# A change to a kernel

A Trainium2 kernel in raw Bass. Each change is traced through the code before it is run; then its result is given, and at the end why.

## The inputs

From the reference program:

~~~python
D_MODEL = 1024
BATCH = 1
SEQ = 256
DEPTH = 2
CHUNK = 64
N_A_LAYERS = max(1, DEPTH // 2)
N_B_LAYERS = DEPTH - N_A_LAYERS
GLA_HEADS = 4
GLA_DK = D_MODEL // 2 // GLA_HEADS
GLA_DV = D_MODEL // GLA_HEADS
GLA_GATE_RANK = 16
GLA_GATE_TAU = 16.0
GLA_HK = GLA_HEADS * GLA_DK
GLA_HV = GLA_HEADS * GLA_DV
GLA_IN = 2 * GLA_HK + 2 * GLA_HV + GLA_GATE_RANK
DIFF_HEADS = 8
DIFF_DH = D_MODEL // (2 * DIFF_HEADS)
DIFF_DV = 2 * DIFF_DH
DIFF_QK = DIFF_HEADS * DIFF_DH
Q_BLOCK = 128
REL_BUCKETS = 32
REL_MAX_DIST = 128
MOE_GROUPS = 4
MOE_EXPERTS_PER_GROUP = 4
MOE_EXPERTS = MOE_GROUPS * MOE_EXPERTS_PER_GROUP
MOE_TOPK = 2
MOE_FF = D_MODEL // 2
DEEPNORM_ALPHA = (2.0 * DEPTH) ** 0.25
DEEPNORM_BETA = (8.0 * DEPTH) ** -0.25
LN_EPS = 1e-5
NEG_INF = -1e30
D_CONV = 256
CONV_GROUPS = 4
CONV_WIDTH = 3
D_GMLP = 256
GMLP_HEADS = 4
GMLP_HEAD_DIM = D_GMLP // GMLP_HEADS
GMLP_CHUNK = 128
HEAD_DIM = 64
NSA_HEADS = 8
NSA_KV_HEADS = 2
NSA_GROUP = NSA_HEADS // NSA_KV_HEADS
def setup_inputs(seed=0):
    out = dict(first_inputs(seed))
    for name, value in second_inputs(seed + 1).items():
        if name != "x":
            out[name + "_2"] = value
    return out
def setup_inputs(seed=0):
    import zlib
    import numpy as np
    out = dict(_drawn_inputs(seed))
    spreads = {}
    factors = {'b_lam_k1': 8.0, 'b_lam_q2': 8.0, 'b_g_sub': 3.939, 'ck_b1_2': 2.935}
    for name, (base, spread) in spreads.items():
        noise = np.random.default_rng([zlib.crc32(name.encode()), seed]).standard_normal(out[name].shape)
        drawn = base * np.exp(spread * noise) if base else spread * noise
        out[name] = jnp.asarray(drawn.astype(out[name].dtype))
    for name, factor in factors.items():
        out[name] = (out[name] * factor).astype(out[name].dtype)
    return out
~~~

## The kernel

This version passes the check below. Parts that the changes do not touch are left out, as marked.

~~~python
import concourse.bass as bass
from concourse import mybir
from contextlib import ExitStack, contextmanager
import math
D = 1024
FF = 2816
CAP = 128
ALPHA = 4.0 ** 0.25
EPS = 1e-5
NEG = -1e30
C_ID, C_J, C_M, C_CAUS, C_VIS, C_TRI, C_OH, C_SEL, C_CADD, C_CMUL, C_I4, C_ONE = (
    0, 128, 256, 384, 512, 640, 768, 1152, 1154, 1186, 1218, 1222)
C_LT = 1224
C_ALL1 = 1352
C_IOTA = 1480
C_OWN = 1608
C_N = 1616
# ... lines 18 to 49 left out
    def then_inc(self, sem, by):
        return self
def nothing(*a, **k):
    return Nothing()
class Lane:
# ... lines 55 to 58 left out
    def wait_ge(self, sem, value):
        if self.e is not None and self.met.get(sem, 0) < value:
            self.met[sem] = value
            self.e.wait_ge(sem, value)
# ... lines 63 to 100 left out
def build(nc, A, cst_d, out):
# ... lines 102 to 112 left out
    def at_(name, shape, dt, off):
        return nc.alloc_sbuf_tensor_at(name, shape, dt, offset=off)
# ... lines 115 to 118 left out
    NR, NS = 7, 4
# ... lines 120 to 124 left out
    BIG = 45056
    big_o = take(BIG)
    sh_o = take(8192)
    gb_o = take(8192)
    B_o = take(8192)
# ... lines 130 to 133 left out
    X = at_("X", [128, 2, 1024], f32, X_o)
    Y = at_("Y", [128, 2, 1024], f32, Y_o)
    XTh = at_("XTh", [128, 8, 256], f32r, XT_o)
    XTl = at_("XTl", [128, 8, 256], f32r, XT_o + 8192)
    hTh = at_("hTh", [128, 22, 256], f32r, big_o)
    hTl = at_("hTl", [128, 22, 256], f32r, big_o + 22528)
    sg = at_("sg", [128, 2, 512], f32, sh_o)
    hd = at_("hd", [128, 2, 512], f32, sh_o + 4096)
    gb = at_("gb", [128, 2, 1024], f32, gb_o)
    cst = at_("cst", [128, C_N], f32, cst_o)
# ... lines 144 to 148 left out
    class Area:
        def __init__(self, suffix=""):
            self.o, self.suffix = big_o, suffix
        def __call__(self, name, shape):
# ... lines 153 to 157 left out
            assert self.o <= big_o + BIG, (name, self.o - big_o)
# ... lines 159 to 173 left out
    comb = small("comb", [128, 2, 16])
# ... lines 175 to 178 left out
    rank = small("rank", [128, 3, 4])
    rest = small("rest", [128, 2, 4])
    gm = small("gm", [128, 2, 4])
    cw_ = small("cwt", [128, 16])
    flag = small("flag", [1, 1], i32)
    fmax = small("fmax", [1, 1])
    cw = small("cw", [128, 2, 3])
    gbs = small("gbs", [128, 4])
# ... lines 187 to 193 stand in the diff
        return ctx.enter_context(nc.semaphore(name))
    unit_used = semaphore("unit_used")
    pe_done = semaphore("pe_done")
    act_done = semaphore("act_done")
    dve_done = semaphore("dve_done")
# ... lines 199 to 203 left out
    landed = {n: semaphore(f"landed_{n}") for n in (
        "x0", "x1", "x", "cst", "rel", "lam", "gs", "w2", "bg", "gn", "line", "H", "gb", "rw", "pein", "mx", "out")}
    count, point, final = {}, {}, {}
    def tick(sem, *name, by=1):
        count[sem] = count.get(sem, 0) + by
        if name:
            point[name] = (sem, count[sem])
        return by
    def on(*name):
        return final.get(name, (None, 0)) if not final else final[name]
    def own(sem):
        return (sem, count.get(sem, 0))
    where, tenant, held, turn = {}, {}, set(), [0]
    def bank(pe, *name, hold=False):
        for _ in range(8):
            b = turn[0] % 8
            turn[0] += 1
            if b not in held:
                break
        else:
            raise RuntimeError("no bank")
        if b in tenant:
            pe.wait_ge(*on("free", *tenant[b]))
        tenant[b] = name
        where[name] = b
        if hold:
            held.add(b)
        return b
    def free(sem, *name):
        point[("free", *name)] = own(sem)
# ... lines 234 to 269 left out
        for hf in range(2):
# ... lines 271 to 317 left out
    def round_units(act, upto):
        while rounded[0] < min(upto + 1, NU):
# ... lines 320 to 322 left out
            if i >= NS:
                act.wait_ge(*on("used", i - NS))
            act.activation(Whi[:, i % NS, 0:m * n], raw[:, i % NR, 0:m * n], ACT.Copy).then_inc(
                w_rounded, tick(w_rounded, "rounded", i))
            rounded[0] += 1
    def rest_units(dve, upto):
        while rested[0] < min(upto + 1, NU):
            i = rested[0]
            _, m, n, _, _ = units[i]
            h = Whi[:, i % NS, 0:m * n]
            if i not in pool_units:
                dve.wait_ge(*on("rounded", i))
                dve.tensor_tensor(Wlo[:, i % NR, 0:m * n], raw[:, i % NR, 0:m * n], h.bitcast(f32),
                                  ALU.subtract).then_inc(w_rest, tick(w_rest, "rest", i))
            rested[0] += 1
    def rest_unit_pool(pool, i):
        if i < NU:
            _, m, n, _, _ = units[i]
            pool.wait_ge(*on("rounded", i))
            pool.tensor_tensor(Wlo[:, i % NR, 0:m * n], raw[:, i % NR, 0:m * n],
                               Whi[:, i % NS, 0:m * n].bitcast(f32),
                               ALU.subtract).then_inc(w_rest_pool, tick(w_rest_pool, "rest", i))
# ... lines 345 to 382 left out
    def job_act(act, name, evac, nt=2, skew=False, hold=0, after=False):
# ... lines 384 to 397 left out
    def job_dve(dve, name, evac, nt=2, skew=False, hold=0, after=False):
        gs_ = groups(name, skew, hold)
        for z, group in enumerate(gs_):
            rest_units(dve, group[-1])
            for t in range(nt):
                if t == 0:
                    yield z - 0.5
                if z == len(gs_) - 1 and evac:
                    evac(t, where[(name, t)])
            ahead = not hold or z < len(gs_) - 1
            if ahead and not after:
                rest_units(dve, group[-1] + NS)
            yield z
            if ahead and after:
                rest_units(dve, group[-1] + NS)
# ... lines 413 to 451 left out
    def turn_pe(pe, name, blocks):
# ... lines 453 to 455 left out
        x.then_inc(pe_done, tick(pe_done, *name))
    def turned(name, n):
        return PS[where[name]][:, 0:n * 128].rearrange("p (k n) -> p k n", n=128)
    def split_act(act, name, dst, src):
        act.wait_ge(*on(*name))
        act.activation(dst, src, ACT.Copy).then_inc(act_done, tick(act_done, "hi", *name))
    def split_dve(dve, name, dst, src, high):
        dve.wait_ge(*on("hi", *name))
        dve.tensor_tensor(dst, src, high.bitcast(f32), ALU.subtract).then_inc(
            dve_done, tick(dve_done, "lo", *name))
        free(dve_done, *name)
    def cols(k0, m, t):
        return slice(None), slice(k0, k0 + m), slice(t * 128, t * 128 + 128)
    xs = at_("xs", [128, 2, 8, 128], f32, Y_o)
    def x_in_act(act, t):
        act.wait_ge(*on("landed", f"x{t}"))
        for g in range(2):
            act.activation(XTh[cols(4 * g, 4, t)], xs[:, t, 4 * g:4 * g + 4, :], ACT.Copy).then_inc(
                act_done, tick(act_done, "hi", "xT", 0, t, g))
    def x_in_dve(dve, t):
        for g in range(2):
            c = cols(4 * g, 4, t)
            dve.wait_ge(*on("hi", "xT", 0, t, g))
            dve.tensor_tensor(XTl[c], xs[:, t, 4 * g:4 * g + 4, :], XTh[c].bitcast(f32), ALU.subtract).then_inc(
# ... lines 480 to 488 left out
    def x_turn_dve(dve, v, t):
        for g in range(2):
            n, c = ("xT", v, t, g), cols(4 * g, 4, t)
            split_dve(dve, n, XTl[c], turned(n, 4), XTh[c])
# ... lines 493 to 539 left out
        for hf in range(2):
# ... lines 541 to 550 left out
    def last_unit(v):
        return jobs[BEFORE[v]][-1]
# ... lines 553 to 573 left out
    def second_dve(dve, v):
        x_turn_dve(dve, v, 1)
        rest_units(dve, last_unit(v) + NS)
# ... lines 577 to 591 left out
        for hf in range(2):
# ... lines 593 to 595 left out
    def outer_act(act, v, name, hold=3):
# ... lines 597 to 602 left out
    def outer_dve(dve, v, name, hold=3):
# ... lines 604 to 667 left out
    def ffn_dve(dve, a, l, v, split=True):
# ... lines 669 to 688 left out
        for hf in range(2):
            name = ("fdown", a, l, hf)
            def evac(t, b):
                sum_half_dve(dve, v, t, hf, b, (name, t), product(name, t))
                if (t, hf) != (1, 1):
                    stats_dve(dve, t, hf)
                if hf == 1:
                    sum_done_dve(dve, v, t, split)
# ... lines 697 to 731 left out
    def gla_pe(pe):
# ... lines 733 to 740 left out
        def q_turn():
            pe.wait_ge(*on("landed", "cst"))
            for g in range(2):
# ... lines 744 to 749 left out
                x.then_inc(pe_done, tick(pe_done, "gqT", g))
        def decays():
# ... lines 752 to 757 left out
            x.then_inc(pe_done, tick(pe_done, "dec"))
            for t in range(2):
                b = bank(pe, "after", t)
                pe.matmul(PS[b][:, :], cst[:, C_M:C_M + 128], la[:, t, :], start=True, stop=True).then_inc(
                    pe_done, tick(pe_done, "after", t))
        def update(c):
            t, p0 = c // 2, 64 * (c % 2)
            pr = slice(p0, p0 + 64)
            for g in range(2):
# ... lines 767 to 773 left out
                x.then_inc(pe_done, tick(pe_done, "update", c, g))
        def read(t):
            for g in range(2):
# ... lines 777 to 786 left out
                x.then_inc(pe_done, tick(pe_done, "read", t, g))
        def line():
            b = bank(pe, "line_mm")
            pe.wait_ge(*on("landed", "rel"))
            pe.matmul(PS[b][0:8, 0:384], rel[:, :], cst[0:32, C_OH:C_OH + 384], start=True, stop=True).then_inc(
# ... lines 792 to 795 left out
        def o_ready(pe, k, t):
            if k % 4 == 0:
                pe.wait_ge(*on("lo", "goT", k // 4, t))
# ... lines 799 to 832 left out
    def gla_act(act):
        def evac(name, key, c, func=ACT.Copy, scale=1.0):
            def f(t, b):
                act.wait_ge(*product(name, t))
                act.activation(gP[:, t, c:c + 512], PS[b][:, :], func, scale=scale).then_inc(
                    act_done, tick(act_done, *key, t))
                free(act_done, name, t)
            return f
        def gates():
# ... lines 842 to 847 left out
            for t in range(2):
                act.wait_ge(*own(act_done))
                act.activation(kd[:, t, :], kd[:, t, :], ACT.Ln, bias=cst[:, C_ONE:C_ONE + 1]).then_inc(
                    act_done, tick(act_done, "log1p", t))
        def q_turned():
            for g in range(2):
                act.wait_ge(*on("gqT", g))
                act.activation(gqT[:, 2 * g:2 * g + 2, :],
                               PS[where[("gqT", g)]][:, :].rearrange("p (h n) -> p h n", n=256),
                               ACT.Copy).then_inc(act_done, tick(act_done, "gqTs", g))
# ... lines 858 to 868 left out
        def read(t):
            for g in range(2):
# ... lines 871 to 877 left out
                act.activation(Y[:, t, g * 512:(g + 1) * 512], PS[b][:, :], ACT.Copy).then_inc(
                    act_done, tick(act_done, "go", t, g))
                free(act_done, "read", t, g)
        def line():
            act.wait_ge(*on("line_mm"))
            act.activation(ln[:, :], PS[where[("line_mm",)]][0:8, 0:384], ACT.Copy).then_inc(
# ... lines 884 to 897 left out
        act.activation(lrT[:, :], PS[where[("gla", "lr")]][0:16, 0:256], ACT.Copy).then_inc(
            act_done, tick(act_done, "lrT"))
        free(act_done, "gla", "lr")
        act.wait_ge(*on("landed", "cst"))
        act.activation(idr[:, :], cst[:, C_ID:C_ID + 128], ACT.Copy).then_inc(act_done, tick(act_done))
        act.activation(mkr[:, :], cst[:, C_CAUS:C_CAUS + 128], ACT.Copy).then_inc(act_done, tick(act_done, "mask"))
# ... lines 904 to 927 left out
    def gla_dve(dve):
# ... lines 929 to 935 left out
        def gates():
            for t in range(2):
                dve.wait_ge(*on("log1p", t))
                dve.scalar_tensor_tensor(la[:, t, :], la[:, t, :], 0.0, kd[:, t, :], ALU.min, ALU.subtract).then_inc(
# ... lines 940 to 981 left out
        def out_turn(g, t):
            n, c = ("goT", g, t), cols(4 * g, 4, t)
            split_dve(dve, n, XTl[c], turned(n, 4), XTh[c])
        def run(n):
            return job_dve(dve, ("gla", n), None, after=True)
        x_in_dve(dve, 0)
        rest_units(dve, 3)
        x_in_dve(dve, 1)
        rest_units(dve, 7)
# ... lines 991 to 995 left out
        for z in run("v1"):
            pass
# ... lines 998 to 1030 left out
    def router_act(act, l):
        act.wait_ge(*on("rw", l))
        act.activation(rwh[:, :, :], rw[:, :, :], ACT.Copy).then_inc(act_done, tick(act_done, "router_hi", l))
    def router_dve(dve, l):
# ... lines 1035 to 1040 stand in the diff
        js = jobs[name]
        bs = [bank(pe, name, t, hold=True) for t in range(2)]
        def logits(t):
            for g in range(2):
                pe.wait_ge(*on("lo", "xT", v, t, g))
            first = True
            for k in range(8):
                for a, w in ((XTh, rwh), (XTh, rwl), (XTl, rwh)):
                    x = pe.matmul(PS[b][:, 32 * t:32 * t + 20], a[:, k, t * 128:(t + 1) * 128], w[:, k, :],
                                  start=first, stop=(k == 7 and a is XTl))
                    first = False
            x.then_inc(pe_done, tick(pe_done, "logits_mm", l))
        def gate(u, t):
            use_unit(pe, js[u], t, bs[t], xt_h, xt_l, ready, 0, 7)
        def ranks():
            b = bank(pe, "ranks", l)
            lt, a1 = cst[:, C_LT:C_LT + 128], cst[:, C_ALL1:C_ALL1 + 128]
# ... lines 1058 to 1062 left out
            pe.matmul(PS[b][:, 8:12], a1, oh[:, 1, :], start=False, stop=True).then_inc(
                pe_done, tick(pe_done, "ranks", l))
# ... lines 1065 to 1072 left out
        ranks()
        gate(1, 1)
        held.difference_update(bs)
    def first_gate_pe(pe, P, l):
        b = bank(pe, "first", l)
        for t in range(2):
            pe.wait_ge(*on("silu", l, t))
            x = pe.matmul(PS[b][:, :], Pm[:, t, 0, :], sg[:, t, :], start=t == 0, stop=t == 1)
        x.then_inc(pe_done, tick(pe_done, "first", l))
    def first_gate_act(act, P, l):
        act.wait_ge(*on("first", l))
        act.activation(sg[:, 0, :], PS[where["first", l]][:, :], ACT.Copy).then_inc(
            act_done, tick(act_done, P.name, "sg", 0, 0))
        free(act_done, "first", l)
    def g_(i):
        return gx[:, i, :]
    def gb_(i):
        return bc(gx[:, i, 0:1], (1, 2), (0, 4))
# ... lines 1091 to 1097 stand in the diff
        act.activation(g_(5), g_(5), ACT.Exp).then_inc(act_done, tick(act_done, "top_exp", l))
        round_units(act, js[0] + NS)
        for t in range(2):
            act.wait_ge(*product(name, t))
            act.activation(sg[:, t, :], PS[where[name, t]][:, :], ACT.Silu).then_inc(
                act_done, tick(act_done, "silu", l, t))
            free(act_done, name, t)
    def first_max(dve, dst, src, tmp, mx, *name):
        dve.wait_ge(*own(dve_done))
        dve.tensor_reduce(mx, src, AX.X, ALU.max).then_inc(dve_done, tick(dve_done))
# ... lines 1108 to 1110 left out
        dve.tensor_tensor(tmp, tmp, bc(cst[:, C_I4:C_I4 + 1], (0, 2), (1, 4)), ALU.mult).then_inc(
            dve_done, tick(dve_done))
        dve.wait_ge(*own(dve_done))
        dve.tensor_reduce(gx[:, 7, :], tmp, AX.X, ALU.max).then_inc(dve_done, tick(dve_done))
        dve.wait_ge(*own(dve_done))
# ... lines 1116 to 1122 stand in the diff
        dve.wait_ge(*on("logits_mm", l))
        dve.wait_ge(*on("rw", l))
        dve.tensor_tensor(lg[:, :, :],
                          PS[where[("logits", l)]][:, 0:64].rearrange("p (t n) -> p t n", n=32)[:, :, 0:20],
# ... lines 1127 to 1129 left out
        dve.tensor_tensor(ex, L4, gb_(0), ALU.subtract).then_inc(dve_done, tick(dve_done, "group_gap", l))
# ... lines 1131 to 1136 left out
        dve.tensor_reduce(el, bc(pk_[:, 0, 0:1], (16, 2), (1, 4), (4, 4)), AX.X, ALU.add).then_inc(
# ... lines 1138 to 1140 left out
        dve.tensor_reduce(g_(2), ex, AX.X, ALU.add).then_inc(dve_done, tick(dve_done))
# ... lines 1142 to 1145 left out
        dve.tensor_tensor(g_(5), g_(4), g_(3), ALU.subtract).then_inc(dve_done, tick(dve_done, "top_gap", l))
        dve.wait_ge(*on("ranks", l))
        dve.tensor_copy(rank[:, :, :], PS[where[("ranks", l)]][:, 0:12].rearrange("p (t g) -> p t g", g=4)
                        ).then_inc(dve_done, tick(dve_done))
        free(dve_done, "ranks", l)
        dve.wait_ge(*own(dve_done))
        dve.tensor_scalar(gm[:, :, :], rank[:, 0:2, :], float(CAP), None, ALU.is_lt).then_inc(dve_done, tick(dve_done))
# ... lines 1153 to 1159 stand in the diff
        dve.wait_ge(*on("top_exp", l))
        dve.scalar_tensor_tensor(g_(6), g_(5), 1.0, g_(2), ALU.add, ALU.mult).then_inc(dve_done, tick(dve_done))
        dve.wait_ge(*own(dve_done))
        dve.tensor_scalar(flag[:, :], fmax[:, :], float(CAP), None, ALU.is_gt).then_inc(
# ... lines 1164 to 1173 left out
        dve.tensor_tensor(bc(comb[:, 0, 0:1], (16, 2), (4, 4), (1, 4)), o1b, ohb, ALU.mult).then_inc(
            dve_done, tick(dve_done, "comb", l))
        rest_units(dve, jobs["gate", l, 0, 0][0] + NS)
    class Path:
        def __init__(self, name, pe, act, dve):
# ... lines 1179 to 1185 stand in the diff
        pe.wait_ge(*on(P.name, "P", g))
        for t in range(2):
            pe.transpose(PS[b][:, t * 128:(t + 1) * 128], Pm[:, t, g, :], cst[:, C_ID:C_ID + 128])
        pe.wait_ge(*on("comb", l))
        for t in range(2):
            x = pe.matmul(PS[b][:, 256:260], Pm[:, t, g, :], comb[:, t, 4 * g:4 * g + 4], start=t == 0, stop=t == 1)
        x.then_inc(P.pe, tick(P.pe, P.name, "PT", g))
# ... lines 1193 to 1199 stand in the diff
    def gather_pe(pe, P, g):
        pe.wait_ge(*on(P.name, "P", g))
        for kg in range(2):
            b = bank(pe, P.name, "xg", g, kg)
            for q in range(4):
                k = 4 * kg + q
                for t in range(2):
                    x = pe.matmul(PS[b][:, q * 128:(q + 1) * 128], X[:, t, k * 128:(k + 1) * 128], Pm[:, t, g, :],
                                  start=t == 0, stop=t == 1)
            x.then_inc(P.pe, tick(P.pe, P.name, "xg", g, kg))
    def gather_act(act, P, g, par):
        for kg in range(2):
            n = (P.name, "xg", g, kg)
            act.wait_ge(*on(*n))
            act.activation(XTh[cols(4 * kg, 4, par)], turned(n, 4), ACT.Copy).then_inc(
                P.act, tick(P.act, "hi", *n))
    def gather_dve(dve, P, g, par):
        for kg in range(2):
            n, c = (P.name, "xg", g, kg), cols(4 * kg, 4, par)
            dve.wait_ge(*on("hi", *n))
            dve.tensor_tensor(XTl[c], turned(n, 4), XTh[c].bitcast(f32), ALU.subtract).then_inc(
                P.dve, tick(P.dve, "lo", *n))
            free(P.dve, *n)
    def scatter_pe(pe, P, g, t, hf, yg):
        c = slice(hf * 512, hf * 512 + 512)
        b = bank(pe, P.name, "scat", g, t, hf)
# ... lines 1226 to 1231 stand in the diff
        n = (P.name, "scat", g, t, hf)
        dve.wait_ge(*on(*n))
        dve.wait_ge(*on("y0", l))
        dve.tensor_tensor(Y[:, t, c], Y[:, t, c], PS[where[n]][:, :], ALU.add).then_inc(
            P.dve, tick(P.dve, "added", *n))
        free(P.dve, *n)
    def gate_act(act, P, g, j, b, name, done):
# ... lines 1239 to 1241 left out
        act.activation(sg[:, u, :], PS[b][:, :], ACT.Silu).then_inc(P.act, tick(P.act, P.name, "sg", g, j))
        free(P.act, *name)
    def up_dve(dve, P, g, j, b, name, done):
        u = j % 2
        dve.wait_ge(*on(P.name, "sg", g, j))
        dve.wait_ge(*done)
        dve.wait_ge(*on(P.name, "cw", g))
        dve.scalar_tensor_tensor(hd[:, u, :], sg[:, u, :], cw_[:, 4 * g + j:4 * g + j + 1], PS[b][:, :],
                                 ALU.mult, ALU.mult).then_inc(P.dve, tick(P.dve, P.name, "hd", g, j))
        free(P.dve, *name)
    def h_turn_pe(pe, P, g, j):
# ... lines 1253 to 1255 left out
        for q in range(4):
            x = pe.transpose(PS[b][:, q * 128:(q + 1) * 128], hd[:, u, q * 128:(q + 1) * 128],
                             cst[:, C_ID:C_ID + 128])
        x.then_inc(P.pe, tick(P.pe, *n))
    def h_turn_act(act, P, g, j, dst):
        n = (P.name, "hT", g, j)
        act.wait_ge(*on(*n))
        act.activation(dst, turned(n, 4), ACT.Copy).then_inc(P.act, tick(P.act, "hi", *n))
    def h_turn_dve(dve, P, g, j, dst, high):
        n = (P.name, "hT", g, j)
        dve.wait_ge(*on("hi", *n))
        dve.tensor_tensor(dst, turned(n, 4), high.bitcast(f32), ALU.subtract).then_inc(
            P.dve, tick(P.dve, "lo", *n))
        free(P.dve, *n)
    MAIN = [Path(("moe", l), pe_done, act_done, dve_done) for l in range(2)]
    OVER = [Path(("over", l), *(semaphore(f"over{l}_{e}") for e in ("pe", "act", "dve"))) for l in range(2)]
    over_landed = [semaphore(f"over{l}_landed") for l in range(2)]
    def moe_pool(pool, l, v):
        pool.wait_ge(*on("comb", l))
        for t in range(2):
            pool.tensor_scalar(Y[:, t, :], X[:, t, :], ALPHA, None, ALU.mult).then_inc(
                pool_done, tick(pool_done, "y0", l))
        overflow_pool(pool, l, pool.soon())
    def moe_pe(pe, l, v):
# ... lines 1280 to 1302 stand in the diff
                for z in job_pe(pe, ("gate", l, g, j), xh, xl, ready, 1) if g + j else ():
                    if z == 0 and j > 0:
                        h_turn_pe(pe, P, g, j - 1)
# ... lines 1306 to 1326 stand in the diff
        x_turn_pe(pe, v + 1, 0)
    def moe_act(act, l, v):
# ... lines 1329 to 1363 stand in the diff
            bias_table_act(act)
        round_units(act, last_unit(v + 1) + 2)
        x_turn_act(act, v + 1, 0)
    def moe_dve(dve, l, v):
# ... lines 1368 to 1400 stand in the diff
                            stats_dve(dve, t, 0)
        overflow_dve(dve, l, place)
        for t in range(2):
# ... lines 1404 to 1408 left out
        rest_units(dve, last_unit(v + 1) + 2)
        x_turn_dve(dve, v + 1, 0)
        norm_a_dve(dve, v + 1, 1)
        norm_b_dve(dve, v + 1, 1)
    ohTh = at_("ov_hTh", [128, 16, 128], f32r, big_o)
    ohTl = at_("ov_hTl", [128, 16, 128], f32r, big_o + 8192)
    oraw = at_("ov_raw", [128, 2048], f32, big_o + 16384)
    ohi = at_("ov_hi", [128, 2048], f32r, big_o + 24576)
    olo = at_("ov_lo", [128, 2048], f32r, big_o + 32768)
    oY = at_("ov_Y", [128, 1024], f32, big_o + 40960)
    def over_steps(l):
        for g in range(4):
# ... lines 1421 to 1426 left out
            for hf in range(2):
                for k in range(0, 16, 4):
                    yield ("down", g, hf), v[:, k:k + 4, hf * 512:hf * 512 + 512], k, 16
    def over_before(lane, l, v):
        lane.wait_ge(*on("used", last_unit(v + 1)))
        lane.wait_ge(*on(MAIN[l].name, "scat", 3, 1, 1))
        lane.wait_ge(*on("y0", l))
    def over_behind(lane, l):
        P = OVER[l]
        lane.wait_ge(*on(P.name, "yg", 3, 1))
        lane.wait_ge(*on("added", P.name, "scat", 3, 1, 1))
    V_OF = (1, 3)
    def overflow_pool(pool, l, place):
        P = OVER[l]
# ... lines 1441 to 1451 left out
    def overflow_act(act, l, place):
        P = OVER[l]
        act.wait_ge(*on("flag", l))
        met = dict(act.met)
        with act.taken(flag[0:1, 0:1], f"over{l}_act", place):
            over_before(act, l, V_OF[l])
            for i, (name, v, k, nk) in enumerate(over_steps(l)):
# ... lines 1459 to 1465 left out
                act.activation(ohi[:, :], oraw[:, :], ACT.Copy).then_inc(P.act, tick(P.act, P.name, "ohi", i))
# ... lines 1467 to 1471 left out
                if k + 4 == nk and name[0] == "down":
                    act.wait_ge(*on(P.name, "omm", i))
                    act.wait_ge(*on(P.name, "scat", g - 1, 1, 1) if g else (None, 0))
                    act.activation(oY[:, name[2] * 512:name[2] * 512 + 512],
                                   PS[where[(P.name, "out", *name)]][:, :], ACT.Copy).then_inc(
# ... lines 1477 to 1480 left out
    def overflow_dve(dve, l, place):
        P = OVER[l]
        dve.wait_ge(*on("flag", l))
        met = dict(dve.met)
        with dve.taken(flag[0:1, 0:1], f"over{l}_dve", place):
            over_before(dve, l, V_OF[l])
            for i, (name, v, k, nk) in enumerate(over_steps(l)):
# ... lines 1488 to 1494 left out
                dve.tensor_tensor(olo[:, :], oraw[:, :], ohi[:, :].bitcast(f32), ALU.subtract).then_inc(
# ... lines 1496 to 1510 left out
    def overflow_pe(pe, l, place):
        P = OVER[l]
        pe.wait_ge(*on("flag", l))
        met, kept, t0 = dict(pe.met), dict(tenant), turn[0]
        with pe.taken(flag[0:1, 0:1], f"over{l}_pe", place):
            over_before(pe, l, V_OF[l])
            held.update(where[MAIN[l].name, "scat", 3, t, 1] for t in range(2))
            for i, (name, v, k, nk) in enumerate(over_steps(l)):
                g = name[1]
                if k == 0 and name == ("gate", g, 0):
                    gather_pe(pe, P, g)
                    place_turn_pe(pe, P, l, g)
                    for kg in range(2):
                        pe.wait_ge(*on("lo", P.name, "xg", g, kg))
# ... lines 1525 to 1537 left out
                if k + 4 == nk:
                    held.discard(b)
                    if name[0] == "up":
                        h_turn_pe(pe, P, g, name[2])
                        pe.wait_ge(*on("lo", P.name, "hT", g, name[2]))
# ... lines 1543 to 1564 left out
    def bias_table_pool(pool):
        pool.wait_ge(*on("landed", "line"))
        pool.wait_ge(*on(MAIN[0].name, "hT", 3, 3))
        fetch(pool, "H", dH[:, :, :], bass.AP(hs_d, 0, [[1, 128], [384, 8], [1, 256]]))
    def bias_table_pe(pe):
        for g in range(4):
            b = bank(pe, "bias", g)
            pe.wait_ge(*on("landed", "H"))
            pe.matmul(PS[b][:, :], cst[:, C_J:C_J + 128], dH[:, 2 * g:2 * g + 2, :].rearrange("p h n -> p (h n)"),
                      start=True, stop=True).then_inc(pe_done, tick(pe_done, "bias", g))
    def bias_table_act(act):
        for g in range(4):
            act.wait_ge(*on("bias", g))
            act.activation(dB[:, 2 * g:2 * g + 2, :], PS[where["bias", g]][:, :].rearrange("p (h n) -> p h n", n=256),
                           ACT.Copy).then_inc(act_done, tick(act_done, "bias_copy"))
            free(act_done, "bias", g)
    def diff_pool(pool):
        for j in range(2):
            sv = dss[:, :, 4 * j:4 * j + 4]
            pool.wait_ge(*on("dss", j))
            pool.tensor_tensor(sv, sv, bc(cst[:, C_ONE + 1:C_ONE + 2], (0, 2), (0, 4)), ALU.pow).then_inc(
                pool_done, tick(pool_done, "drr", j))
        norm_pool(pool, 3)
    def diff_pe(pe):
        ready = x_ready(2)
        def trs():
# ... lines 1591 to 1596 left out
            x.then_inc(pe_done, tick(pe_done, "dT", 0, 0))
        def scores(h):
            pe.wait_ge(*on("dTs", 3, h // 4))
            pe.wait_ge(*on("kz"))
            for t in range(2):
# ... lines 1602 to 1606 left out
                x.then_inc(pe_done, tick(pe_done, "score", h, t))
        def flip(h):
# ... lines 1609 to 1614 left out
            x.then_inc(pe_done, tick(pe_done, "flip", h))
        def values(h):
# ... lines 1617 to 1623 left out
            x.then_inc(pe_done, tick(pe_done, "value", h))
# ... lines 1625 to 1628 left out
        def o_ready(pe, k, t):
            if k % 4 == 0:
                pe.wait_ge(*on("lo", "doT", k // 4, t))
# ... lines 1632 to 1668 left out
    def diff_act(act):
        def evac(key, c, scale=1.0):
            name = ("df", *key)
            def f(t, b):
                n = units[jobs[name][0]][2]
                act.wait_ge(*product(name, t))
                act.activation(dP[:, t, c:c + n], PS[b][:, 0:n], ACT.Copy, scale=scale).then_inc(
                    act_done, tick(act_done, "dP", *key, t))
                free(act_done, name, t)
            return f
        def part(m, j):
# ... lines 1680 to 1684 left out
            if m < 2:
                act.activation(dT[:, 4 * m + 2 * j:4 * m + 2 * j + 2, :], src, ACT.Copy, scale=0.125).then_inc(
                    act_done, tick(act_done, "dTs", m, j))
            else:
                for odd in range(2):
                    ps = slice(64 * odd, 64 * odd + 64)
# ... lines 1691 to 1770 left out
    def diff_dve(dve):
        def zeros():
            for odd in range(2):
                ps = slice(64 * (1 - odd), 64 * (1 - odd) + 64)
# ... lines 1775 to 1952 left out
        P, qT, kz = M.P, M.qT, M.kz
# ... lines 1954 to 2132 left out
    def mixer_act(act, l, v):
        M = MX[l]
        P, qT, kz = M.P, M.qT, M.kz
        def evac(n, c, func=ACT.Copy):
            name = ("mx", l, n)
            w = min(units[jobs[name][0]][2], 2560 - c)
            def f(t, b):
                act.wait_ge(*product(name, t))
                act.activation(P[:, t, c:c + w], PS[b][:, 0:w], func).then_inc(act_done, tick(act_done, "mP", l, n, t))
                if n == "kw":
                    act.activation(M.gl[:, t, :], PS[b][:, 256:280], ACT.Sigmoid).then_inc(
                        act_done, tick(act_done, "gl", l, t))
                free(act_done, name, t)
            return f
# ... lines 2147 to 2173 left out
        def keys_cmp():
            act.wait_ge(*on("kc", l))
            for g in range(2):
                ps = slice(64 * g, 64 * g + 64)
# ... lines 2178 to 2180 left out
        def k_turn():
            act.wait_ge(*on("kT", l))
            for g in range(2):
                ps = slice(64 * g, 64 * g + 64)
# ... lines 2185 to 2221 left out
        def values(i):
            g, t = ITEMS[i]
            act.wait_ge(*on("mo", l, i))
            ps = slice(64 * g, 64 * g + 64)
# ... lines 2226 to 2281 left out
    def mixer_dve(dve, l, v):
        M = MX[l]
        P = M.P
# ... lines 2285 to 2297 left out
        def windows():
            dve.wait_ge(*on("pein", l))
            for i in range(2):
                for g in range(2):
                    b = where[("window", l, i, g)]
                    dve.wait_ge(*on("window", l, i, g))
                    for l2 in range(2):
                        ps = slice(64 * l2, 64 * l2 + 64)
# ... lines 2306 to 2625 left out
~~~

## The check

Each version is built for the chip and then run in the instruction-level simulator with its race detector on. The run must end, and the outputs must be finite and agree with the reference within bounds. A version can fail by a data race, a semaphore race, a deadlock, NaN or inf, wrong values, a read of memory that it has not written, or a refusal by the build. The simulator fills memory that was never written with NaN and refuses most reads of bytes that still belong to an earlier tile. The race detector takes semaphore waits and drains, with what follows from them, as order. Queue order serves between TensorE's matmuls and transposes, except in the row-tile case below; on another engine it does not order a compute instruction's write after an earlier compute instruction's read, whatever the distance. It also counts as data races, when nothing orders them, two engines on one PSUM bank and 32-partition quadrant, reads included; two matmuls from different row tiles of one tiling mode into one bank and quadrant; and two Pool instructions in which different Q7 cores both read or both write the same 16 partitions, the cores being counted from each operand's start partition. A wait on an engine's compute instruction covers its earlier compute instructions. Most reads of SBUF or PSUM bytes last written under another tensor's name are refused, padding included.

## Change 1, to the kernel above

~~~diff
--- before.py
+++ after.py
@@ -187,7 +187,8 @@
     b1 = small("b1", [128, 2])
     Pm = at_("Pm", [128, 2, 4, 128], f32, B_o)
     PT = at_("PT", [128, 4, 256], f32, B_o + 4096)
-    Yg = [at_(f"Yg{i}", [128, 1024], f32, big_o + 22528 * i + 16384) for i in range(2)]
+    Pmr = at_("Pmr", [128, 2, 4, 128], f32r, B_o)
+    PTr = at_("PTr", [128, 4, 256], f32r, B_o + 4096)
     hs_d = nc.dram_tensor("line_scratch", [8, 384], f32, kind="Internal")
     PS = [ctx.enter_context(nc.psum_tensor(f"ps{i}", [128, 512], f32)) for i in range(8)]
     def semaphore(name):
@@ -1035,6 +1036,49 @@
         dve.wait_ge(*on("router_hi", l))
         dve.tensor_tensor(rwl[:, :, :], rw[:, :, :], rwh[:, :, :].bitcast(f32), ALU.subtract).then_inc(
             dve_done, tick(dve_done, "router", l))
+    Xnh = at_("Xnh", [128, 2, 1024], f32r, big_o)
+    Xnl = at_("Xnl", [128, 2, 1024], f32r, big_o + 8192)
+    mTh = at_("mo_hTh", [128, 16, 128], f32r, big_o)
+    mTl = at_("mo_hTl", [128, 16, 128], f32r, big_o + 8192)
+    XGh = (XTh, at_("XGh", [128, 8, 256], f32r, big_o + 16384))
+    XGl = (XTl, at_("XGl", [128, 8, 256], f32r, big_o + 24576))
+    Ygh = at_("Ygh", [128, 1024], f32r, big_o + 32768)
+    Ygl = at_("Ygl", [128, 1024], f32r, big_o + 36864)
+    def x_split_act(act, l, v, t):
+        act.wait_ge(*on("x", v, t))
+        act.activation(Xnh[:, t, :], X[:, t, :], ACT.Copy).then_inc(act_done, tick(act_done, "xn_hi", l, t))
+    def x_split_dve(dve, l, t):
+        dve.wait_ge(*on("xn_hi", l, t))
+        dve.tensor_tensor(Xnl[:, t, :], X[:, t, :], Xnh[:, t, :].bitcast(f32), ALU.subtract).then_inc(
+            dve_done, tick(dve_done, "xn", l))
+    def gather_two_pe(pe, l, p):
+        P = MAIN[l]
+        pe.wait_ge(*on(P.name, "P", 2 * p + 1))
+        pe.wait_ge(*on("xn", l))
+        for kg in range(4):
+            b = bank(pe, P.name, "xg", p, kg)
+            for q in range(2):
+                k = 2 * kg + q
+                for t in range(2):
+                    for a in (Xnh, Xnl):
+                        x = pe.matmul(PS[b][:, q * 256:(q + 1) * 256], a[:, t, k * 128:(k + 1) * 128],
+                                      Pmr[:, t, 2 * p:2 * p + 2, :], start=t == 0 and a is Xnh, stop=t == 1 and a is Xnl)
+            x.then_inc(pe_done, tick(pe_done, P.name, "xg", p, kg))
+    def gathered(l, p, kg):
+        return PS[where[MAIN[l].name, "xg", p, kg]][:, :].rearrange("p (k n) -> p k n", n=256)
+    def gather_two_act(act, l, p):
+        for kg in range(4):
+            n = (MAIN[l].name, "xg", p, kg)
+            act.wait_ge(*on(*n))
+            act.activation(XGh[p][:, 2 * kg:2 * kg + 2, :], gathered(l, p, kg), ACT.Copy).then_inc(
+                act_done, tick(act_done, "hi", *n))
+    def gather_two_dve(dve, l, p):
+        for kg in range(4):
+            n, k = (MAIN[l].name, "xg", p, kg), slice(2 * kg, 2 * kg + 2)
+            dve.wait_ge(*on("hi", *n))
+            dve.tensor_tensor(XGl[p][:, k, :], gathered(l, p, kg), XGh[p][:, k, :].bitcast(f32),
+                              ALU.subtract).then_inc(dve_done, tick(dve_done, "lo", *n))
+            free(dve_done, *n)
     def route_pe(pe, l, v):
         b = bank(pe, "logits", l, hold=True)
         name, ready = ("gate", l, 0, 0), x_ready(v)
@@ -1091,7 +1135,9 @@
     def route_act(act, l, v):
         ex, name = o4[:, 1, :, :], ("gate", l, 0, 0)
         js = jobs[name]
+        x_split_act(act, l, v, 0)
         second_act(act, v)
+        x_split_act(act, l, v, 1)
         act.wait_ge(*on("group_gap", l))
         act.activation(ex, ex, ACT.Exp).then_inc(act_done, tick(act_done, "group_exp", l))
         act.wait_ge(*on("top_gap", l))
@@ -1116,7 +1162,10 @@
         dve.tensor_tensor(dst, tmp, bc(gx[:, 7, 0:1], (1, 2), (0, 4)), ALU.is_equal).then_inc(
             dve_done, tick(dve_done, *name))
     def route_dve(dve, l, v):
-        second_dve(dve, v)
+        x_turn_dve(dve, v, 1)
+        for t in range(2):
+            x_split_dve(dve, l, t)
+        rest_units(dve, last_unit(v) + NS - 1)
         tmp, ex, el, o1, o2 = (o4[:, i, :, :] for i in range(5))
         L4 = lg[:, :, 0:4]
         OH = oh[:, :, :]
@@ -1153,7 +1202,8 @@
         dve.wait_ge(*own(dve_done))
         dve.tensor_tensor(gm[:, :, :], gm[:, :, :], oh[:, :, :], ALU.mult).then_inc(dve_done, tick(dve_done))
         dve.wait_ge(*own(dve_done))
-        place_dve(dve, MAIN[l], 0, rank, gm)
+        for g in range(2):
+            place_dve(dve, MAIN[l], g, rank, gm)
         dve.tensor_scalar(rest[:, :, :], rank[:, 0:2, :], float(CAP), None, ALU.subtract).then_inc(
             dve_done, tick(dve_done))
         dve.tensor_reduce(fmax[:, :], rank[0:1, 2, :], AX.X, ALU.max).then_inc(dve_done, tick(dve_done))
@@ -1179,7 +1229,7 @@
             self.name, self.pe, self.act, self.dve = name, pe, act, dve
     def place_dve(dve, P, g, rk, mask):
         for t in range(2):
-            dve.tensor_scalar(Pm[:, t, g, :], cst[:, C_IOTA:C_IOTA + 128], rk[:, t, g:g + 1], mask[:, t, g:g + 1],
+            dve.tensor_scalar(Pmr[:, t, g, :], cst[:, C_IOTA:C_IOTA + 128], rk[:, t, g:g + 1], mask[:, t, g:g + 1],
                               ALU.is_equal, ALU.mult).then_inc(P.dve, tick(P.dve, P.name, "P", g))
     def place_turn_pe(pe, P, l, g):
         b = bank(pe, P.name, "PT", g)
@@ -1193,7 +1243,7 @@
     def place_turn_act(act, P, g):
         b = where[(P.name, "PT", g)]
         act.wait_ge(*on(P.name, "PT", g))
-        act.activation(PT[:, g, :], PS[b][:, 0:256], ACT.Copy).then_inc(P.act, tick(P.act, P.name, "PTs", g))
+        act.activation(PTr[:, g, :], PS[b][:, 0:256], ACT.Copy).then_inc(P.act, tick(P.act, P.name, "PTs", g))
         act.activation(cw_[:, 4 * g:4 * g + 4], PS[b][:, 256:260], ACT.Copy).then_inc(
             P.act, tick(P.act, P.name, "cw", g))
         free(P.act, P.name, "PT", g)
@@ -1226,6 +1276,14 @@
         pe.wait_ge(*on(P.name, "PTs", g))
         pe.wait_ge(*on(P.name, "yg", g, hf))
         pe.matmul(PS[b][:, :], PT[:, g, t * 128:(t + 1) * 128], yg[:, c], start=True, stop=True).then_inc(
+            P.pe, tick(P.pe, P.name, "scat", g, t, hf))
+    def scatter_halves_pe(pe, P, g, t, hf):
+        c = slice(hf * 512, hf * 512 + 512)
+        b = bank(pe, P.name, "scat", g, t, hf)
+        pe.wait_ge(*on(P.name, "PTs", g))
+        pe.wait_ge(*on(P.name, "yg", g, hf))
+        pe.matmul(PS[b][:, :], PTr[:, g, t * 128:(t + 1) * 128], Ygh[:, c], start=True, stop=False)
+        pe.matmul(PS[b][:, :], PTr[:, g, t * 128:(t + 1) * 128], Ygl[:, c], start=False, stop=True).then_inc(
             P.pe, tick(P.pe, P.name, "scat", g, t, hf))
     def scatter_dve(dve, P, l, g, t, hf):
         c = slice(hf * 512, hf * 512 + 512)
@@ -1280,23 +1338,23 @@
         P = MAIN[l]
         place = pe.soon()
         route_pe(pe, l, v)
-        gather_pe(pe, P, 0)
+        gather_two_pe(pe, l, 0)
         first_gate_pe(pe, P, l)
         place_turn_pe(pe, P, l, 0)
         for g in range(4):
             par = g % 2
             ps = slice(par * 128, par * 128 + 128)
             def xh(k, t):
-                return XTh[:, k, ps]
+                return XGh[g // 2][:, k, ps]
             def xl(k, t):
-                return XTl[:, k, ps]
+                return XGl[g // 2][:, k, ps]
             def hh(k, t):
-                return hTh[:, k, ps]
+                return mTh[:, k, :]
             def hl(k, t):
-                return hTl[:, k, ps]
+                return mTl[:, k, :]
             def ready(pe, k, t):
-                if k % 4 == 0:
-                    pe.wait_ge(*on("lo", P.name, "xg", g, k // 4))
+                if k % 2 == 0:
+                    pe.wait_ge(*on("lo", P.name, "xg", g // 2, k // 2))
             def h_ready(pe, k, t):
                 pe.wait_ge(*on("lo", P.name, "hT", g, k // 4))
             for j in range(4):
@@ -1306,21 +1364,21 @@
                     elif z == 0 and g > 0:
                         for t in range(2):
                             for hf in range(2):
-                                scatter_pe(pe, P, g - 1, t, hf, Yg[1 - par])
+                                scatter_halves_pe(pe, P, g - 1, t, hf)
                 for z in job_pe(pe, ("up", l, g, j), xh, xl, ready, 1):
-                    pass
+                    if z + g + j == 0:
+                        gather_two_pe(pe, l, 1)
             for hf in range(2):
                 for z in job_pe(pe, ("down", l, g, hf), hh, hl, h_ready, 1, hold=int((g, hf) == (3, 1))):
                     if z == 0 and hf == 0:
                         h_turn_pe(pe, P, g, 3)
                     if z == 0 and hf == 1 and g < 3:
-                        gather_pe(pe, P, g + 1)
                         place_turn_pe(pe, P, l, g + 1)
                     if z == 0 and hf == 1 and g == 3:
                         for t in range(2):
-                            scatter_pe(pe, P, 3, t, 0, Yg[1])
+                            scatter_halves_pe(pe, P, 3, t, 0)
         for t in range(2):
-            scatter_pe(pe, P, 3, t, 1, Yg[1])
+            scatter_halves_pe(pe, P, 3, t, 1)
         overflow_pe(pe, l, place)
         if l == 0:
             bias_table_pe(pe)
@@ -1329,35 +1387,33 @@
         P = MAIN[l]
         place = act.soon()
         route_act(act, l, v)
-        gather_act(act, P, 0, 0)
+        gather_two_act(act, l, 0)
         first_gate_act(act, P, l)
         place_turn_act(act, P, 0)
         round_units(act, jobs["gate", l, 0, 0][1] + NS)
         for g in range(4):
-            par = g % 2
             for j in range(4):
                 name = ("gate", l, g, j)
                 def gate(t, b):
                     gate_act(act, P, g, j, b, (name, t), product(name, t))
                 for z in job_act(act, name, gate, 1) if g + j else ():
                     if z == 0 and j > 0:
-                        h_turn_act(act, P, g, j - 1, hTh[cols(4 * (j - 1), 4, par)])
+                        h_turn_act(act, P, g, j - 1, mTh[:, 4 * j - 4:4 * j, :])
                 for z in job_act(act, ("up", l, g, j), None, 1):
-                    pass
+                    if z + g + j == 0:
+                        gather_two_act(act, l, 1)
             for hf in range(2):
                 name = ("down", l, g, hf)
                 def evac(t, b):
                     act.wait_ge(*product(name, t))
-                    if g > 1:
-                        act.wait_ge(*on(P.name, "scat", g - 2, 1, 1))
-                    act.activation(Yg[par][:, hf * 512:hf * 512 + 512], PS[b][:, :], ACT.Copy).then_inc(
-                        act_done, tick(act_done, P.name, "yg", g, hf))
-                    free(act_done, name, t)
+                    if g > 0:
+                        act.wait_ge(*on(P.name, "scat", g - 1, 1, 1))
+                    act.activation(Ygh[:, hf * 512:hf * 512 + 512], PS[b][:, :], ACT.Copy).then_inc(
+                        act_done, tick(act_done, P.name, "yg_hi", g, hf))
                 for z in job_act(act, name, evac, 1, hold=int((g, hf) == (3, 1))):
                     if z == 0 and hf == 0:
-                        h_turn_act(act, P, g, 3, hTh[cols(12, 4, par)])
+                        h_turn_act(act, P, g, 3, mTh[:, 12:16, :])
                     if z == 0 and hf == 1 and g < 3:
-                        gather_act(act, P, g + 1, 1 - par)
                         place_turn_act(act, P, g + 1)
         overflow_act(act, l, place)
         if l == 0:
@@ -1368,33 +1424,37 @@
         P = MAIN[l]
         place = dve.soon()
         route_dve(dve, l, v)
-        gather_dve(dve, P, 0, 0)
+        gather_two_dve(dve, l, 0)
         rest_units(dve, jobs["gate", l, 0, 0][1] + NS)
-        for g in range(1, 4):
+        for g in range(2, 4):
             place_dve(dve, P, g, rank, gm)
         for g in range(4):
-            par = g % 2
             for j in range(4):
                 name = ("up", l, g, j)
                 def up(t, b):
                     up_dve(dve, P, g, j, b, (name, t), product(name, t))
                 for z in job_dve(dve, ("gate", l, g, j), None, 1) if g + j else ():
                     if z == 0 and j > 0:
-                        c = cols(4 * (j - 1), 4, par)
-                        h_turn_dve(dve, P, g, j - 1, hTl[c], hTh[c])
+                        c = slice(4 * j - 4, 4 * j)
+                        h_turn_dve(dve, P, g, j - 1, mTl[:, c, :], mTh[:, c, :])
                     elif z == 0 and g > 0:
                         for t in range(2):
                             for hf in range(2):
                                 scatter_dve(dve, P, l, g - 1, t, hf)
                 for z in job_dve(dve, name, up, 1):
-                    pass
+                    if z + g + j == 0:
+                        gather_two_dve(dve, l, 1)
             for hf in range(2):
-                for z in job_dve(dve, ("down", l, g, hf), None, 1, hold=int((g, hf) == (3, 1))):
+                name = ("down", l, g, hf)
+                def evac(t, b):
+                    c = slice(hf * 512, hf * 512 + 512)
+                    dve.wait_ge(*on(P.name, "yg_hi", g, hf))
+                    dve.tensor_tensor(Ygl[:, c], PS[b][:, :], Ygh[:, c].bitcast(f32), ALU.subtract).then_inc(
+                        dve_done, tick(dve_done, P.name, "yg", g, hf))
+                    free(dve_done, name, t)
+                for z in job_dve(dve, name, evac, 1, hold=int((g, hf) == (3, 1))):
                     if z == 0 and hf == 0:
-                        c = cols(12, 4, par)
-                        h_turn_dve(dve, P, g, 3, hTl[c], hTh[c])
-                    if z == 0 and hf == 1 and g < 3:
-                        gather_dve(dve, P, g + 1, 1 - par)
+                        h_turn_dve(dve, P, g, 3, mTl[:, 12:16, :], mTh[:, 12:16, :])
                     if z == 0 and hf == 1 and g == 3:
                         for t in range(2):
                             scatter_dve(dve, P, l, 3, t, 0)
~~~

### Trace

**Step 1. The hunks.**
- 187: `Yg` goes; `Pmr` and `PTr` (f32r) are new names on the bytes of `Pm` (`B_o`) and `PT` (`B_o + 4096`).
- 1035: adds `Xnh/Xnl`, `mTh/mTl`, `XGh[1]/XGl[1]`, `Ygh/Ygl` in the big area, `x_split_*` (points `xn_hi`, `xn`) and `gather_two_*` (four banks per pair `p`).
- 1091: `route_act` splits `X` for both tiles.
- 1116: `route_dve` inlines `second_dve`, adds the low split, and rests units to `last_unit(v) + NS - 1`.
- 1153: groups 0 and 1 are placed in the route.
- 1179: `place_dve` writes `Pmr`.
- 1193: `place_turn_act` writes `PTr`.
- 1226: `scatter_halves_pe`, two matmuls per bank.
- 1280, 1306: `moe_pe` uses the pair gather, `XG*`, `mT*` and the new scatter.
- 1329: `moe_act` writes `Ygh`, waits on `scat g-1`, and no longer frees the down bank.
- 1368: `moe_dve` writes `Ygl` and frees the down bank.

**Step 2. Space.** Offsets from `big_o`: `Xnh`/`mTh` 0–8192, `Xnl`/`mTl` 8192–16384, `XGh[1]` 16384–24576, `XGl[1]` 24576–32768, `Ygh` 32768–36864, `Ygl` 36864–40960. `BIG` is 45056 and `oY` begins at 40960. `Pmr` is 2·4·128·4 = 4096 bytes and `PTr` 4·256·4 = 4096, which fills the 8192 of `B_o`. Nothing new is taken.

**Step 3. Operands.** Both operands of each new matmul are f32r in SBUF. Outputs are 256 or 512 fp32 columns, within one bank. Each new VectorE subtract takes at most one tensor input from PSUM (`gathered(...)` or `PS[b]`), the limit that the Trainium skill, PSUM — Partial Sum Buffer, states. The moving operand `Pmr[:, t, 2p:2p+2, :]` is 256 contiguous elements per partition, equal to the output width.

**Step 4. The split of X.** ScalarE waits on `("x", v, t)` and writes `Xnh[:, t]`. VectorE waits on `xn_hi` and writes `Xnl[:, t]`. `tick(dve_done, "xn", l)` is named twice, so the point holds the t = 1 value, and `gather_two_pe` waits on it. Through `xn_hi` for t = 1 this covers both ScalarE writes too. The lines that tick `"x"`, the body of `second_act` and the earlier users of `big_o` are left out.

**Step 5. One fewer rested unit.** With `NS = 4` the route rests up to `last_unit(v) + 3` in place of `+ 4`. `rest_units(dve, jobs["gate", l, 0, 0][0] + NS)` at the end of `route_dve` catches up. The unit list and the calls of `gate(u, t)` other than `gate(1, 1)` are left out, so no cycle can be shown from the printed lines.

**Step 6. The gather for p = 0.** The PE waits on `P 1`, whose increment on `dve_done` follows that of `P 0`, and on `xn`. For kg = 0, q = 0 (k = 0) four matmuls go to columns 0:256, with `start` on (t = 0, `Xnh`) and `stop` on (t = 1, `Xnl`). For q = 1 (k = 1) columns 256:512 open with a new `start`. That clears the bank's written-bits but not its data, and the first group is closed by then. The last trip, kg = 3, has k = 6 and 7. ScalarE writes `XTh[:, 2kg:2kg+2, :]` after waiting on the gather's `pe_done` point, which covers the earlier logits and gate matmuls that read `XTh`. VectorE reads the same bank only after `hi` and then frees it, so the two readers never overlap. All reads by the matmuls here are of `Pmr`, `Xnh` and `Xnl`, written under those names.

**Step 7. Who writes `Pm`?** After the change the printed writer of these bytes is `dve.tensor_scalar(Pmr[:, t, g, :], ...)`. The next PE call after `gather_two_pe(pe, l, 0)` is `first_gate_pe`, which no hunk touches:
`pe.matmul(PS[b][:, :], Pm[:, t, 0, :], sg[:, t, :], start=t == 0, stop=t == 1)`.
At l = 0, t = 0 it reads bytes 0–512 from `B_o` in each partition under the name `Pm`. The PE has already waited on `P 1`, so on every schedule those bytes were last written under the name `Pmr`. Does a bitcast close this? The line names the separate tensor `Pm`, not `Pmr.bitcast(f32)`. The check refuses such a read of bytes last written under another tensor's name, so the run stops at this matmul.

**Step 8. The old names further on.** `place_turn_pe` has `pe.transpose(..., Pm[:, t, g, :], ...)` and a matmul on `Pm[:, t, g, :]` with `comb`. In the overflow branch `gather_pe` reads `Pm` and `scatter_pe` reads `PT`, which is now written as `PTr`. All of these come after the read of step 7.

**Step 9. The gather for p = 1 and the `mT` alias.** It is issued at z = g = j = 0 of the first up job. `job_dve` yields −0.5, 0, 0.5, …, so the condition holds once there; the yields of `job_pe` and `job_act` are left out. It waits on `P 3`, placed by VectorE before its group loop. Can `mTh` overwrite `Xnh` too early? The first write is `h_turn_act` for (g, j) = (0, 0), at gate (0, 1), behind `on("hT", 0, 0)` on `pe_done`. That transpose is issued after the gather, so the wait covers its reads. `mTl` follows through `hi`. For g = 1 to 3 the same wait covers the down matmuls of g − 1, which read `mTh`.

**Step 10. Indices of the group loop.** g = 0 reads `XG[0]` columns 0:128, g = 1 columns 128:256, g = 2 `XG[1]` 0:128 and g = 3 `XG[1]` 128:256. These match the column order of `Pmr[:, t, 2p:2p+2, :]`. `ready` at k = 0, 2, 4, 6 waits on `lo` for kg = 0 to 3.

**Step 11. The single `Ygh/Ygl` buffer.** For g > 0 ScalarE waits on `scat (g-1, 1, 1)` before it writes. That scatter is issued at gate (g, 0), ahead of down g, so the wait can be met. VectorE writes `Ygl` after `yg_hi`, which carries that order and separates the two readers of the bank. The removed `free(act_done, ...)` reappears on `dve_done`. At g = 3 the hf = 0 scatter reads columns 0:512 while hf = 1 writes 512:1024. The overflow tensors that alias these bytes stand behind `over_before`, which waits on `scat (3, 1, 1)`.

**Step 12. Weighing.** Steps 2 to 6 and 9 to 11 show no refusal, race or cycle in the printed lines. The read of `Pm` in `first_gate_pe` is certain on every schedule and comes in the first MoE layer, directly after the first gather. The later reads of `Pm` and `PT` rank behind it. The forecast is a refused read of bytes that belong to another tensor's name.

Verdict before the run: it reads memory that it has not written, or goes out of bounds (chance of passing: 10 in 100).

### Result

The version read memory that it had not written, or went out of bounds.

~~~text
RuntimeError: Attempt to read data for sbuf tensor Pm_90 (id: 48) accessed memory that's potentially conflicting with
  - Pmr_92 (line 114, 
~~~

## Trying a fix

Step 7 found it: the PE reads `Pm` in `first_gate_pe` after `place_dve` wrote those bytes as `Pmr`; the message names both (cut after line 114). Step 8's reads of `Pm` and `PT` share the slip. The patch gives each the written tensor, bitcast to f32.

~~~diff
--- before.py
+++ after.py
@@ -1122,5 +1122,5 @@
         for t in range(2):
             pe.wait_ge(*on("silu", l, t))
-            x = pe.matmul(PS[b][:, :], Pm[:, t, 0, :], sg[:, t, :], start=t == 0, stop=t == 1)
+            x = pe.matmul(PS[b][:, :], Pmr[:, t, 0, :].bitcast(f32), sg[:, t, :], start=t == 0, stop=t == 1)
         x.then_inc(pe_done, tick(pe_done, "first", l))
     def first_gate_act(act, P, l):
@@ -1236,8 +1236,8 @@
         pe.wait_ge(*on(P.name, "P", g))
         for t in range(2):
-            pe.transpose(PS[b][:, t * 128:(t + 1) * 128], Pm[:, t, g, :], cst[:, C_ID:C_ID + 128])
+            pe.transpose(PS[b][:, t * 128:(t + 1) * 128], Pmr[:, t, g, :].bitcast(f32), cst[:, C_ID:C_ID + 128])
         pe.wait_ge(*on("comb", l))
         for t in range(2):
-            x = pe.matmul(PS[b][:, 256:260], Pm[:, t, g, :], comb[:, t, 4 * g:4 * g + 4], start=t == 0, stop=t == 1)
+            x = pe.matmul(PS[b][:, 256:260], Pmr[:, t, g, :].bitcast(f32), comb[:, t, 4 * g:4 * g + 4], start=t == 0, stop=t == 1)
         x.then_inc(P.pe, tick(P.pe, P.name, "PT", g))
     def place_turn_act(act, P, g):
@@ -1255,5 +1255,5 @@
                 k = 4 * kg + q
                 for t in range(2):
-                    x = pe.matmul(PS[b][:, q * 128:(q + 1) * 128], X[:, t, k * 128:(k + 1) * 128], Pm[:, t, g, :],
+                    x = pe.matmul(PS[b][:, q * 128:(q + 1) * 128], X[:, t, k * 128:(k + 1) * 128], Pmr[:, t, g, :].bitcast(f32),
                                   start=t == 0, stop=t == 1)
             x.then_inc(P.pe, tick(P.pe, P.name, "xg", g, kg))
@@ -1276,5 +1276,5 @@
         pe.wait_ge(*on(P.name, "PTs", g))
         pe.wait_ge(*on(P.name, "yg", g, hf))
-        pe.matmul(PS[b][:, :], PT[:, g, t * 128:(t + 1) * 128], yg[:, c], start=True, stop=True).then_inc(
+        pe.matmul(PS[b][:, :], PTr[:, g, t * 128:(t + 1) * 128].bitcast(f32), yg[:, c], start=True, stop=True).then_inc(
             P.pe, tick(P.pe, P.name, "scat", g, t, hf))
     def scatter_halves_pe(pe, P, g, t, hf):
~~~

Every printed read of the placement bytes now names the tensor that `place_dve` or `place_turn_act` writes, and the f32 view keeps the operand types of those matmuls and transposes. The placement entries are 0 or 1, so f32r storage loses nothing. No wait, count or space changes. What remains is a fault behind the first refusal, such as an order on the big area or on rested units that rests on left-out lines; a pass is likelier. Chance of passing: 77 in 100.

The patched version passed the check.

The pass confirms that the names were at fault. The patch only quiets the check: the same bytes are read in the same order, and the patched version was not run on a chip. It gives up no overlap. No run tested the hunks singly. The 0-or-1 entries rest partly on left-out lines that make `oh`. The old declarations stay without a printed use. Keeping `Pmr` and `PTr` as the only declarations, with the same bitcast reads, should also serve.

## Why change 1 failed

The rule comes from the stated check: most reads of bytes last written under another tensor's name are refused, that of the matmul in `first_gate_pe` among them. A wait orders the read after the write but does not change the name under which the bytes were written.

Before the change `place_dve` and `place_turn_act` wrote under the same names that the later matmuls read, so these lines were safe.

Only the checker objects: the read has the same bytes and is ordered after the write by the wait on `P` (not run on a chip).

The trace in hindsight. Step 7 decided it. Of the further reads in step 8, the patched version bitcasts all the printed ones, in `place_turn_pe`, `gather_pe` and `scatter_pe`. The overflow branch is taken on `flag`, and nothing printed shows whether the run took it; its call of `scatter_pe` also stands in left-out lines.

Steps 4, 5 and 9 rested on left-out lines: the ticks of `"x"`, the unit list, and the yields of `job_pe` and `job_act`. The wait on `hT` in step 9 is printed in `h_turn_act`, but the name `n` that `h_turn_pe` ticks is set in left-out lines. The patched version leaves the `NS - 1` rest, the `mTh` alias on `Xnh` and the single `Ygh/Ygl` buffer unchanged, so its pass closes those doubts in the simulator.

To carry over. When a change gives a buffer a second tensor name on the same offset to get another dtype and moves the write to it, list every remaining read under the old name, in untouched functions and branches too; most that run on bytes last written under the new name are refused.
